# A change to a kernel

A Trainium2 kernel in raw Bass. Each change is traced through the code before it is run; then its result is given, and at the end why.

## The inputs

From the reference program:

~~~python
D_MODEL = 1024
BATCH = 1
SEQ = 256
DEPTH = 2
GRID_W = 64
CTX_LEN = 256
EPS = 1e-6
N_MOD = 6
MLA_HEADS = 4
Q_LORA = 256
KV_LORA = 128
QK_NOPE = 64
QK_ROPE = 32
V_HEAD = 64
MLA_WIDTH = MLA_HEADS * V_HEAD
MLA_SCALE = (QK_NOPE + QK_ROPE) ** -0.5
ROPE_THETA = 10000.0
Q_BLOCK = 128
SC_WIDTH = 256
SC_KERNEL = 3
SSD_HEADS = 8
SSD_HEAD_DIM = 64
SSD_WIDTH = SSD_HEADS * SSD_HEAD_DIM
SSD_GROUPS = 2
SSD_STATE = 64
SSD_CONV = 3
SSD_CHUNK = 128
SSD_GN = SSD_GROUPS * SSD_STATE
SSD_XBC = SSD_WIDTH + 2 * SSD_GN
D_MIX = MLA_WIDTH + SC_WIDTH + SSD_WIDTH
IN_MLA = Q_LORA + KV_LORA + QK_ROPE
IN_SC = 3 * SC_WIDTH
IN_SSD = SSD_WIDTH + SSD_XBC + 2 * SSD_HEADS
D_IN = IN_MLA + IN_SC + IN_SSD
D_FF = 4 * D_MODEL
HEAD_DIM = 64
PLE_DIM = 256
BLOCK = 128
N_MIXERS = 3
LN_EPS = 1e-5
DEEPNORM_ALPHA = (2 * DEPTH) ** 0.25
DEEPNORM_BETA = (8 * DEPTH) ** -0.25
A_GROUPS = ((128, 1), (512, 4), (2048, 16))
A_HEADS = D_MODEL // HEAD_DIM
A_WIDTH = A_HEADS * HEAD_DIM
def setup_inputs(seed=0):
    out = dict(first_inputs(seed))
    for name, value in second_inputs(seed + 1).items():
        if name != "x":
            out[name + "_2"] = value
    return out
def setup_inputs(seed=0):
    import zlib
    import numpy as np
    out = dict(_drawn_inputs(seed))
    spreads = {}
    factors = {'ctx': 4.209,
     'mla_q_norm': 8.0,
     'w_uq': 3.072,
     'mla_kv_norm': 8.0,
     'ssd_conv_b': 8.0,
     'ssd_d': 30.777,
     'b_sinks_2': 8.0,
     'ssd_a_log': 7.032,
     'ssd_dt_bias': 2.987,
     'ssd_norm': 3.229}
    for name, (base, spread) in spreads.items():
        noise = np.random.default_rng([zlib.crc32(name.encode()), seed]).standard_normal(out[name].shape)
        drawn = base * np.exp(spread * noise) if base else spread * noise
        out[name] = jnp.asarray(drawn.astype(out[name].dtype))
    for name, factor in factors.items():
        out[name] = (out[name] * factor).astype(out[name].dtype)
    return out
~~~

## The kernel

This version passes the check below. Parts that the changes do not touch are left out, as marked.

~~~python
import math
import numpy as np
import concourse.bass as bass
from concourse import mybir
F32 = mybir.dt.float32
F32R = mybir.dt.float32r
ALU = mybir.AluOpType
ACT = mybir.ActivationFunctionType
AX = mybir.AxisListType
P = 128
D = 1024
KC = D // P
SEQ = 256
T = 2 * SEQ
# ... lines 15 to 21 left out
MLA_HEADS, NOPE, ROPE, VH = 4, 64, 32, 64
# ... lines 23 to 32 left out
HEADS = 16
SCALE = HEAD ** -0.5
RAW_SLOTS, HALF_SLOTS = 4, 3
# ... lines 36 to 49 left out
def constants():
# ... lines 51 to 56 left out
    half = ROPE // 2
# ... lines 58 to 86 left out
class Signal:
    def __init__(self, name, sem, counts):
        self.name, self.sem, self.counts, self.n, self.mine = name, sem, counts, 0, {}
    newest = [None]
    def tick(self, *keys):
        self.n += 1
        Signal.newest[0] = self
        for k in keys:
            self.mine[k] = self.n
        return self.sem, 1
    def at(self, key):
        return self.counts[key] if self.counts is not None else 1
class Waits:
    def __init__(self, engine):
        self.engine, self.reached = engine, {}
    def wait_ge(self, signal, value):
        if value > self.reached.get(signal.name, 0):
            self.reached[signal.name] = value
            self.engine.wait_ge(signal.sem, value)
class Unit:
# ... lines 107 to 112 stand in the diff
        signals[name] = Signal(name, nc.alloc_semaphore(name), None if counts is None else counts[name])
        return signals[name]
    def so_far():
        s = Signal.newest[0]
# ... lines 117 to 161 left out
    s_ln_x = signal("ln_x")
# ... lines 163 to 185 left out
    s_o2 = signal("o2")
# ... lines 187 to 197 left out
    s_parts_g2 = signal("parts_g2")
# ... lines 199 to 201 left out
    s_pt2 = signal("pt2")
# ... lines 203 to 226 left out
    s_t2 = signal("t2")
# ... lines 228 to 247 left out
    s_ya = signal("ya")
# ... lines 249 to 253 left out
    def at(name, shape, offset, dt=F32):
        return nc.alloc_sbuf_tensor_at(name, shape, dt, offset=offset).ap()
# ... lines 256 to 272 left out
    XT = place("XT", [P, KC, T])
    ident = place("ident_sb", [P, P])
# ... lines 275 to 300 left out
    (xtok,), _ = region(R3, [("xtok", [P, 4, D])])
    (vrow,), _ = region(R5, [("vrow", [P, 3, P])])
# ... lines 303 to 306 left out
    (SQM, RSM, ROT), _ = region(o, [("SQM", [P, 2, T]), ("RSM", [P, 2, T]), ("ROT", [P, 4, SEQ])])
# ... lines 308 to 311 left out
    (SQS, RSS), _ = region(R3, [("SQS", [P, 4, T]), ("RSS", [P, 2, T])])
    (XN0, XN1, H320, H321, XN2, XN3), o = region(R5, [(n, [P, T]) for n in ("XN0", "XN1", "H320", "H321", "XN2", "XN3")])
    (SQ0, SQ1, ACC, RS), _ = region(R5 + 2 * size([P, KC, T]), [(n, [P, T]) for n in ("SQ0", "SQ1", "ACC", "RS")])
# ... lines 315 to 323 left out
    (FH, FL), _ = region(R5, [("FH", [P, KC, T], F32R), ("FL", [P, KC, T], F32R)])
    (R320, R321, FQ0, FQ1), _ = region(R5 + 2 * size([P, KC, T]), [(n, [P, T]) for n in ("R320", "R321", "FQ0", "FQ1")])
# ... lines 326 to 332 left out
    (PH, PL_), _ = region(o, [("PH", [P, 2, SEQ], F32R), ("PLo", [P, 2, SEQ], F32R)])
# ... lines 334 to 337 left out
    (V32, PJ, SQ8, YO0, YO1), _ = region(S0, [("V32", [P, KC, SEQ]), ("PJ", [P, KC, SEQ]), ("SQ8", [P, KC, SEQ])] + [(f"YO{i}", [P, D]) for i in (0, 1)])
    YO = [YO0, YO1]
    SH, RR, YA, AP_, AZ, AQ, AK, AV = [SH0, SH1], [RR0, RR1], [YA0, YA1], [AP0, AP1], [AZ0, AZ1], [AQ0, AQ1], [AK0, AK1], [AV0, AV1]
# ... lines 341 to 346 left out
    consts_in = nc.alloc_semaphore("consts_in")
    small_w_in = nc.alloc_semaphore("small_w_in")
# ... lines 349 to 365 stand in the diff
    two = [(0, P), (P, P)]
    def w_in_units(l):
        t1 = ALL if l == 0 else X
        w, x = A["w_in"][l], ("h", l, "mix")
        fm(w, 0, COL_KV, 160, [(0, P), (P, 32)], "win", (l, "kv"), x, [ALL] * 2)
        fm(w, 0, 0, 256, two, "win", (l, "q"), x, [t1] * 2)
        fm(w, 0, COL_XBC + 512, 272, two + [(256, 16)], "win", (l, "bc"), x, [ALL] * 3)
        fm(w, 0, COL_XBC, 256, two, "win", (l, "xs0"), x, [ALL] * 2)
        fm(w, 0, COL_XBC + 256, 256, two, "win", (l, "xs1"), x, [ALL] * 2)
        fm(w, 0, COL_GC, 256, two, "win", (l, "gc"), x, [t1] * 2)
        fm(w, 0, COL_VAL, 256, two, "win", (l, "val"), x, [t1] * 2)
        fm(w, 0, COL_GB, 256, two, "win", (l, "gb"), x, [t1] * 2)
        fm(w, 0, COL_Z, 256, two, "win", (l, "z0"), x, [t1] * 2)
        fm(w, 0, COL_Z + 256, 256, two, "win", (l, "z1"), x, [t1] * 2)
# ... lines 380 to 383 left out
    for l in range(LAYERS):
# ... lines 385 to 392 left out
        def filler(n):
            for _ in range(n):
                if fill:
                    ll, i = fill.pop(0)
# ... lines 397 to 422 left out
        for i in range(4):
            fm(A["w_out"][l], 0, 256 * i, 256, two, "wout", (l, i), ("y", l), [t1] * 2)
# ... lines 425 to 427 left out
        for g in range(4):
            for i in range(4):
                fm(A["w_ff1"][l], 0, g * D + 256 * i, 256, two, "ff1", (l, g, i), ("h", l, "ffn"), [t1] * 2)
            for i in range(4):
                fm(A["w_ff2"][l], g * D, 256 * i, 256, two, "ff2", (l, g, i), ("f", l, g), [t1] * 2)
        steps.append(("mod_fuse", l, "g2"))
        steps.append(("post", l, "ffn"))
# ... lines 435 to 471 stand in the diff
        steps.append(("ln", i))
        proj_unit(i, 1)
        for j in range(4):
            fm(A["ple_w_gate_2"][i], 0, 256 * j, 256, two, "gate", (i, j), ("g2", i), seq2)
# ... lines 476 to 480 left out
    N_HALF = 2 * len(units)
    mods = [u.key for u in units if u.kind == "mod"]
# ... lines 483 to 489 stand in the diff
    def half_size(u):
        return 2 * u.n if u.kind == "proj" else 4 * u.n
# ... lines 492 to 496 left out
    def vec2(name, j=0, n=1):
        a, _ = VEC2[name]
        return VT[2][:, a + j:a + j + n]
# ... lines 500 to 504 left out
        kind = u.x[0]
        if kind in ("h", "y"):
# ... lines 507 to 512 left out
    def parts2(kind, i):
        return (HA, LA_) if (kind == "y2") == (i == 1) else (YH, YL)
# ... lines 515 to 517 left out
    def _(engine):
        sp = Waits(engine)
        def load(dst, src, s):
            nc.sync.dma_start(dst, src).then_inc(s, 16)
        for j in range(2):
            load(xtok[:, j, :], A["ctx"][0, j * P:(j + 1) * P, :], consts_in)
            load(xtok[:, 2 + j, :], A["x"][0, j * P:(j + 1) * P, :], consts_in)
        n = 4
        for name, dst in (("ident", ident), ("rope", rope), ("axial", axial), ("tri", tri), ("tri_neg", tri_neg), ("last", last)):
# ... lines 527 to 530 left out
        for l in range(LAYERS):
            for name, (r, m) in VEC.items():
                src = A[name][l]
                if name in ("sc_conv_w", "ssd_conv_w"):
                    src = src.rearrange("a (b p) -> (a b) p", p=P)
                else:
                    src = src.rearrange("(a p) -> a p", p=P)
                load(vrow[r:r + m, l, :], src, consts_in)
                n += 1
        for name, (r, m) in VEC2.items():
            if name == "c":
                src = A["c"][0]
            elif name == "c_ctx":
                src = A["c_ctx"]
            else:
                src = A[name[:4] + "_2"][int(name[-1])]
# ... lines 547 to 564 left out
        for u in units:
            if u.id >= RAW_SLOTS:
                sp.wait_ge(s_lo_ready, s_lo_ready.at(2 * (u.id - RAW_SLOTS) + 1))
            for off, width, src in u.loads:
                dst = raw[u.id % RAW_SLOTS][:, off:off + width].rearrange("p (k n) -> p k n", n=u.n)
# ... lines 570 to 573 left out
            if u.kind == "aq" and u.key == (0, 0, 0):
                sp.wait_ge(s_parts2, s_parts2.at((0, KC - 1)))
                load(mask_a, A["k_mask_a"], masks_in)
                load(mask_b, A["k_mask_b"], masks_in)
                for i in range(LAYERS):
                    load(ptok[:, :, i, :], A["p_2"][i, 0].rearrange("(a p) n -> p a n", p=P), masks_in)
# ... lines 580 to 584 left out
    def _(engine):
        pe = Waits(engine)
        readers = [()] * 8
        def acquire(b, *read_by):
            for signal, key in readers[b]:
                pe.wait_ge(signal, signal.at(key))
            readers[b] = read_by
            return banks[b]
        gemm_turn = [0]
        def next_bank(tag, *read_by):
            gemm_turn[0] += 1
            bank_of[tag] = gemm_turn[0] % 3
            return acquire(gemm_turn[0] % 3, *read_by)
        def block_readers(u, bi):
            if u.kind == "win":
                return ((s_val if u.key[1] == "val" else s_u_out, u.key + (bi,)),)
            if u.kind in ("aq", "ak"):
# ... lines 602 to 604 left out
            signal = {"wout": s_y_copy, "ff1": s_relu, "ff2": s_f_add, "av": s_v2, "az": s_z2, "gate": s_sg, "out2": s_v32}[u.kind]
            return ((signal, u.key + (bi,)),)
        def mm3(o, wh, wl, xh, xl, start, stop):
# ... lines 608 to 614 stand in the diff
                pe.wait_ge(s_mod_row, s_mod_row.at(key))
                b = acquire(6, (s_mod_t, key))
# ... lines 617 to 623 stand in the diff
                for half in (0, 1):
                    s = (2 * u.id + half) % HALF_SLOTS
                    pe.wait_ge(s_lo_ready, s_lo_ready.at(2 * u.id + half))
                    for kk in range(4):
                        k = 4 * half + kk
# ... lines 629 to 631 left out
                    ins.then_inc(*s_gemm.tick(("half", 2 * u.id + half), ("blk", u.id, half)))
                mod_flush()
                pending.append(u.key)
# ... lines 635 to 641 stand in the diff
                        m = 4 * u.key[1] + 2 * half + j
                        b = next_bank((u.id, 2 * half + j), (s_pj, (u.key[0], m)))
                        for k in range(2):
                            pe.wait_ge(s_p_lo, s_p_lo.at(u.key[0]))
                            w = slice(k * 256 + j * P, k * 256 + j * P + P)
                            ins = mm3(b[:, 0:SEQ], whi[s][:, w], wlo[s][:, w], xh[:, k, :], xl[:, k, :], k == 0, k == 1)
                        keys = [("blk", u.id, 2 * half + j)] + ([("half", 2 * u.id + half)] if j == 1 else [])
                        ins.then_inc(*s_gemm.tick(*keys))
# ... lines 650 to 657 stand in the diff
                    t = u.t[bi]
                    token_major = u.kind == "av" or (u.kind == "bkv" and bi == 1)
                    if half == 0:
                        if token_major and u.kind == "bkv":
                            open_[bi] = tuple(next_bank((u.id, 1 + tt), *block_readers(u, 1 + tt)) for tt in (0, 1))
                        else:
                            open_[bi] = next_bank((u.id, bi), *block_readers(u, bi))
                    b = open_[bi]
                    for kk in range(4):
                        k = 4 * half + kk
                        pe.wait_ge(ready, ready.at(u.x[1:] + (k,)))
                        first, final = k == 0, k == KC - 1
                        if u.kind == "av":
# ... lines 671 to 689 left out
                    if bi == len(u.blocks) - 1:
                        keys.append(("half", 2 * u.id + half))
# ... lines 692 to 695 left out
        def init():
            engine.wait_ge(consts_in, 16 * CONSTS)
            pe.wait_ge(s_ones, s_ones.at(0))
            for i in range(3):
                n = VEC_ROWS if i < 2 else VEC2_ROWS
                b = next_bank(("vec", i), (s_vt, i))
                nc.tensor.transpose(b[:, 0:n], vrow[0:n, i, :], ident[0:n, 0:n]).then_inc(*s_init_t.tick(("vec", i)))
# ... lines 703 to 707 left out
        def total(summed, key, src, n, ready, ready_key, read_by):
            b = acquire(7, read_by)
            pe.wait_ge(ready, ready.at(ready_key))
            nc.tensor.matmul(b[:, 0:n], ones, src, start=True, stop=True).then_inc(*summed.tick(key))
# ... lines 712 to 837 left out
        def ssd_out(l):
            t = t_of(l)
            n = t[1] - t[0]
            for g in (0, 1):
                b = acquire(3 + g, (s_inv, ("ssd", l, g)))
# ... lines 843 to 846 left out
        def norm(l, which):
            t = ALL if which == "mix" else t_of(l)
            b = acquire(7, (s_inv, ("n", l, which)))
# ... lines 850 to 856 left out
        def att2(ih):
            i, h = ih
            G = 3 if i == 0 else 1
            buf, hl = (h // 4) % 2, h % 4
            blk, r = hl // 2, slice(64 * (hl % 2), 64 * (hl % 2) + 64)
            q = AQ[buf]
            b0 = acquire(3, (s_mx2, (ih, 0)))
            acquire(4, (s_mx2, (ih, 1)))
            acquire(5, (s_mx2, (ih, 1)))
            for g in range(G):
                pe.wait_ge(s_rope2, s_rope2.at((i, h // 4, g, "aq", blk)))
                if i == 0:
                    pe.wait_ge(s_rope2, s_rope2.at((i, h // 4, g, "ak", blk)))
                    k_ = AK[buf][r, g, blk, :]
                else:
                    pe.wait_ge(s_rope2, s_rope2.at((1, 0, "kb", 0)))
                    k_ = AK[0][r, 0, h // 8, :]
# ... lines 874 to 884 stand in the diff
            for g in range(G):
# ... lines 886 to 899 stand in the diff
                for g in range(G):
                    pe.wait_ge(s_v2, s_v2.at((i, h // 4, g, 0)))
                    pe.wait_ge(s_v2, s_v2.at((i, h // 4, g, 1)))
            else:
                pe.wait_ge(s_vb2, s_vb2.at(1))
            def v(g, kt):
                return AV[buf][:, g, kt, blk * P:blk * P + P] if i == 0 else AV[0][:, h // 8, kt, 0:P]
            for g in range(G):
                nc.tensor.matmul(b[:, 0:SEQ], v(g, 0), APT[:, g * SEQ:(g + 1) * SEQ], start=g == 0, stop=False)
# ... lines 909 to 915 stand in the diff
            b = acquire(7, (s_inv, ("ln", i)))
            for k in range(KC):
# ... lines 918 to 920 left out
        def p_split(i):
            engine.wait_ge(masks_in, 64)
            b = acquire(6, (s_p_lo, i))
            for k in range(2):
                for j in range(2):
                    ins = nc.tensor.transpose(b[:, k * SEQ + j * P:k * SEQ + (j + 1) * P], ptok[:, j, i, k * P:(k + 1) * P], ident)
            ins.then_inc(*s_p_t.tick(i))
        def out_step():
            for j in range(2):
                for k in range(KC):
                    if k % 4 == 0:
                        b = acquire(3 + k // 4, (s_out_rows, (j, k // 4)))
                    pe.wait_ge(s_x2_new, s_x2_new.at((1, k)))
                    ins = nc.tensor.transpose(b[:, (k % 4) * P:(k % 4) * P + P], XT[:, k, SEQ + j * P:SEQ + (j + 1) * P], ident)
                    if k % 4 == 3:
                        ins.then_inc(*s_out_t.tick((j, k // 4)))
# ... lines 937 to 943 stand in the diff
                mod_flush()
            elif kind == "norm":
# ... lines 946 to 963 left out
                ssd_state(*args)
            elif kind == "ssd_head":
                ssd_head(*args)
# ... lines 967 to 978 stand in the diff
                ln_sum(*args)
            elif kind == "ln":
# ... lines 981 to 984 left out
    def _(engine):
        act = Waits(engine)
        f = nc.scalar.activation
        Signal.newest[0] = None
        split_at = [0]
        def splits(upto):
            while split_at[0] <= min(upto, N_HALF - 1):
# ... lines 992 to 995 left out
                if h >= HALF_SLOTS:
                    act.wait_ge(s_gemm, s_gemm.at(("half", h - HALF_SLOTS)))
# ... lines 998 to 1002 left out
        def run_late():
            while late:
                late.pop(0)()
                act.wait_ge(*so_far())
        def bank(u, bi):
            act.wait_ge(s_gemm, s_gemm.at(("blk", u.id, bi)))
            return banks[bank_of[(u.id, bi)]]
        def square_y(l, which, m):
# ... lines 1011 to 1017 left out
            f(SQ[m % 2][:, t[0]:t[1]], YM[:, m, t[0]:t[1]], ACT.Square, scale=2 * D ** -0.5).then_inc(*s_sq.tick(("p", l, which, m)))
        xp_turn = [0]
        sh_turn = [0]
        def unit(u):
# ... lines 1022 to 1026 left out
            if kind == "mod":
# ... lines 1028 to 1030 left out
                act.wait_ge(s_gemm, s_gemm.at(("blk", u.id, 1)))
                f(mrow[n % 2][0:4, :], banks[bank_of[(u.id, 0)]][0:4, 0:256], ACT.Copy).then_inc(*s_mod_row.tick(u.key))
            elif kind == "win":
                l, part = u.key
                if part == "val":
                    return
                for bi, (c0, m) in enumerate(u.blocks):
# ... lines 1038 to 1045 left out
                    elif part in ("q", "gc", "gb"):
                        dst = {"q": QC, "gc": GC, "gb": GB}[part]
                        f(dst[:, bi, t[0]:t[1]], ps, ACT.Copy).then_inc(*key(u.key + (bi,)))
                    elif part in ("z0", "z1"):
                        f(ZS[:, 2 * int(part[1]) + bi, t[0]:t[1]], ps, ACT.Silu).then_inc(*key(u.key + (bi,)))
                    elif part == "bc" and bi == 2:
                        f(dtT[0:16, :], ps, ACT.Copy).then_inc(*key(u.key + (bi,)))
                    else:
# ... lines 1054 to 1059 left out
                        def silu(l=l, j=j, n=xp_turn[0]):
                            act.wait_ge(s_conv, s_conv.at(n))
                            f(XC[:, j, :], CV[n % 2], ACT.Silu, bias=vec(l, "ssd_conv_b", j)).then_inc(*s_xc.tick((l, j), ("n", n)))
# ... lines 1063 to 1089 left out
            elif kind in ("aq", "ak") or kind == "bkv":
# ... lines 1091 to 1100 left out
                if kind == "bkv":
                    for tt in (0, 1):
                        b = bank(u, 1)
                        b = banks[bank_of[(u.id, 1 + tt)]]
                        src = b[:, 0:P].rearrange("p (h d) -> p h d", h=2)
# ... lines 1106 to 1108 left out
            elif kind == "av":
                i, hq, g = u.key
                if hq >= 2:
                    act.wait_ge(s_o2, s_o2.at((i, 4 * (hq - 2) + 3)))
                for bi in (0, 1):
                    f(AV[hq % 2][:, g, bi, :], bank(u, bi)[:, 0:256], ACT.Copy).then_inc(*s_v2.tick(u.key + (bi,)))
            elif kind == "az":
                i, hq, g = u.key
                if hq >= 2:
                    act.wait_ge(s_ya, s_ya.at((i, 4 * (hq - 2) + 3)))
                for bi in (0, 1):
                    f(AZ[hq % 2][:, bi, :], bank(u, bi)[:, 0:SEQ], ACT.Silu).then_inc(*s_z2.tick(u.key + (bi,)))
            elif kind == "proj":
                i, part = u.key
# ... lines 1123 to 1127 left out
            elif kind == "gate":
                i, j = u.key
                for bi in (0, 1):
# ... lines 1131 to 1134 left out
                    if i == 0:
                        def part(m=m):
                            act.wait_ge(s_x2_new, s_x2_new.at((0, m)))
                            f(parts2("x2", 1)[0][:, m, :], XT[:, m, SEQ:T], ACT.Copy).then_inc(*s_x2_hi.tick((1, m)))
                        late.append(part)
        def init():
# ... lines 1141 to 1144 left out
            for k in range(KC):
                act.wait_ge(s_init_t, s_init_t.at(("x", k)))
                f(XT[:, k, :], banks[bank_of[("x", k)]], ACT.Copy).then_inc(*s_xt.tick(k))
# ... lines 1148 to 1152 left out
        def half_root(summed, key, src, dst, eps):
            act.wait_ge(summed, summed.at(key))
            f(dst, src, ACT.Abs_reciprocal_sqrt, bias=eps_c[:, eps:eps + 1]).then_inc(*s_rs.tick(key))
        def norm(l, which):
            t = ALL if which == "mix" else t_of(l)
            sl = slice(t[0], t[1])
            for k in range(KC):
# ... lines 1160 to 1165 left out
                f(SQ[k % 2][:, sl], XT[:, k, sl], ACT.Square, scale=2 * D ** -0.5).then_inc(*s_sq.tick(("n", l, which, k)))
# ... lines 1167 to 1179 left out
        def mla_norm(l):
# ... lines 1181 to 1184 left out
            act.wait_ge(s_gemm, s_gemm.at(("blk", last_win[l], 1)))
# ... lines 1186 to 1285 left out
        def att2(ih):
            i, h = ih
            G = 3 if i == 0 else 1
            c = 16 + 16 * (h % 2)
            p_ = AP_[h % 2]
            for j, (a, n) in enumerate(((0, G * P), (G * P, G * SEQ))):
                act.wait_ge(s_mx2, s_mx2.at((ih, 2 + j)))
                f(p_[:, a:a + n], p_[:, a:a + n], ACT.Exp, bias=small[:, c + 2 + j:c + 3 + j], scale=SCALE,
                  accum_out=small[:, c + 4 + j:c + 5 + j]).then_inc(*s_e2.tick((ih, j)))
# ... lines 1295 to 1301 stand in the diff
            if prev:
                act.wait_ge(s_o2, s_o2.at(prev))
            for n in range((G * 384 + 511) // 512):
# ... lines 1305 to 1316 stand in the diff
            kind, args = st[0], st[1:]
            act.wait_ge(*so_far())
            if kind == "unit":
                unit(args[0])
# ... lines 1321 to 1350 left out
            elif kind == "split2":
                for k in range(KC):
# ... lines 1353 to 1364 stand in the diff
                f(PH, banks[6].rearrange("p (k t) -> p k t", k=2), ACT.Copy).then_inc(*s_p_hi.tick(i))
            elif kind == "ln_sum":
                i = args[0]
                act.wait_ge(s_ln_total, s_ln_total.at((i, "mean")))
                f(SH[0], banks[7][:, 0:SEQ], ACT.Copy, scale=1.0 / D).then_inc(*s_ln_stat.tick((i, "mean")))
                for k in range(KC):
                    act.wait_ge(s_ln_d, s_ln_d.at((i, k)))
                    f(SQ8[:, k, :], V32[:, k, :], ACT.Square, scale=2 * D ** -0.5).then_inc(*s_ln_sq.tick((i, k)))
            elif kind == "ln":
                i = args[0]
                half_root(s_ln_total, ("ln", i), banks[7][:, 0:SEQ], SH[1], 1)
# ... lines 1376 to 1381 stand in the diff
                    for half in (0, 1):
                        act.wait_ge(s_out_t, s_out_t.at((j, half)))
                        f(YO[j][:, 512 * half:512 * half + 512], banks[3 + half], ACT.Copy).then_inc(*s_out_rows.tick((j, half)))
    @ctx_block.vector
    def _(engine):
        dve = Waits(engine)
        v = nc.vector
        Signal.newest[0] = None
        split_at = [0]
        def splits(upto):
            while split_at[0] <= min(upto, N_HALF - 1):
# ... lines 1393 to 1396 left out
                v.tensor_tensor(wlo[h % HALF_SLOTS][:, 0:n], raw[u.id % RAW_SLOTS][:, (h % 2) * n:(h % 2) * n + n],
                                whi[h % HALF_SLOTS][:, 0:n].bitcast(F32), ALU.subtract).then_inc(*s_lo_ready.tick(h))
                split_at[0] += 1
        late = []
        def run_late():
            while late:
                late.pop(0)()
# ... lines 1404 to 1407 left out
        def bank(u, bi):
            dve.wait_ge(s_gemm, s_gemm.at(("blk", u.id, bi)))
            return banks[bank_of[(u.id, bi)]]
        def rest(dst, src, hi, ready):
            v.tensor_tensor(dst, src, hi.bitcast(F32), ALU.subtract).then_inc(*ready)
# ... lines 1413 to 1422 left out
        def unit(u):
# ... lines 1424 to 1432 left out
            elif kind == "win":
                l, part = u.key
# ... lines 1435 to 1489 left out
            elif kind in ("aq", "ak", "bkv"):
                for bi in ((0, 1) if kind != "bkv" else (0,)):
# ... lines 1492 to 1494 left out
                    i, hq, g = (1, 0, 0) if kind == "bkv" else u.key
# ... lines 1496 to 1500 left out
                    if kind != "bkv":
                        if hq >= 2:
                            dve.wait_ge(s_s2, s_s2.at((i, 4 * (hq - 2) + 3)))
                        dst = (AQ if kind == "aq" else AK)[hq % 2]
                        v.tensor_tensor(dst[:, g, bi, :], RR[n % 2], SH[n % 2], ALU.add)\
                            .then_inc(*s_rope2.tick(key, ("n", n)))
                    else:
                        for kv in (0, 1):
                            for dup in (0, 1):
                                r, o = slice(64 * kv, 64 * kv + 64), slice(64 * dup, 64 * dup + 64)
                                ins = v.tensor_tensor(AK[0][o, 0, kv, :], RR[n % 2][r], SH[n % 2][r], ALU.add)
                        ins.then_inc(*s_rope2.tick(key, ("n", n)))
                    sh_turn[0] += 1
            elif kind == "out2":
                i, j = u.key
                for bi in (0, 1):
                    m = 2 * j + bi
                    v.scalar_tensor_tensor(out=V32[:, m, :], in0=XT[:, m, SEQ:T], scalar=ALPHA, in1=bank(u, bi)[:, 0:SEQ],
                                           op0=ALU.mult, op1=ALU.add).then_inc(*s_v32.tick(u.key + (bi,)))
                    def add(i=i, m=m):
                        dve.wait_ge(s_v32, s_v32.at((i, m // 2, m % 2)))
                        if m == 0:
                            ins = v.tensor_copy(RR[0], V32[:, 0, :])
                        else:
                            dve.wait_ge(s_ln_acc, s_ln_acc.at((i, "mean", m - 1)))
                            ins = v.tensor_tensor(RR[0], RR[0], V32[:, m, :], ALU.add)
                        ins.then_inc(*s_ln_acc.tick((i, "mean", m), *([(i, "mean")] if m == KC - 1 else [])))
                    late.append(add)
            elif kind == "gate":
                i, j = u.key
                for bi in (0, 1):
# ... lines 1532 to 1537 stand in the diff
                    if i == 0:
                        def part(m=m):
                            dve.wait_ge(s_x2_hi, s_x2_hi.at((1, m)))
                            dve.wait_ge(s_x2_new, s_x2_new.at((0, m)))
                            hi, lo = parts2("x2", 1)
                            rest(lo[:, m, :], XT[:, m, SEQ:T], hi[:, m, :], s_parts2.tick((1, m)))
                        late.append(part)
        def conv(l, name, j, blocks, src, dst, signal, key, s0=0):
            dve.wait_ge(s_vt, s_vt.at(l))
            w = [vec(l, name, blocks * k + j) for k in range(3)]
            chain(v.tensor_scalar(dst, src[:, s0:2, 0:256], w[0], None, ALU.mult))
            chain(v.scalar_tensor_tensor(out=dst, in0=src[:, s0:2, 1:257], scalar=w[1], in1=dst, op0=ALU.mult, op1=ALU.add))
            ins = v.scalar_tensor_tensor(out=dst, in0=src[:, s0:2, 2:258], scalar=w[2], in1=dst, op0=ALU.mult, op1=ALU.add)
# ... lines 1551 to 1555 left out
        def mod_flush(key):
            if key in flushed:
                return
            flushed.add(key)
            l, i = key
            dve.wait_ge(s_mod_col, s_mod_col.at(key))
            v.tensor_reduce(modT[l][:, 2 * i:2 * i + 2, :], banks[6][:, 0:8].rearrange("p (b h c) -> p b c h", b=2, h=2), AX.X, ALU.add)\
                .then_inc(*s_mod_t.tick(key))
        def mod_fuse(l, part):
            dve.wait_ge(s_vt, s_vt.at(l))
            a, n, last_key = {"mix": (0, 16, (l, 7)), "g1": (16, 8, (l, 11)), "ffn": (24, 16, (l, 19)), "g2": (40, 8, (l, 23))}[part]
            dve.wait_ge(s_mod_t, s_mod_t.at(last_key))
            m = modT[l][:, a:a + n, :]
            chain(v.tensor_tensor(m, m, bc(vec(l, "b_mod", a, n).unsqueeze(2), [P, n, 2]), ALU.add))
            if part in ("mix", "ffn"):
                g = vec(l, "g_pre_mix" if part == "mix" else "g_pre_ffn", 0, KC)
                v.scalar_tensor_tensor(out=fA, in0=modT[l][:, a + KC:a + 2 * KC, :], scalar=1.0, in1=bc(g.unsqueeze(2), [P, KC, 2]),
                                       op0=ALU.add, op1=ALU.mult).then_inc(*s_fused.tick((l, part)))
            else:
                g = vec(l, "g_post_mix" if part == "g1" else "g_post_ffn", 0, KC)
                v.tensor_tensor(fG, m, bc(g.unsqueeze(2), [P, KC, 2]), ALU.mult).then_inc(*s_fused.tick((l, part)))
        def refine(key, src, h, tmp, eps):
# ... lines 1578 to 1580 left out
            v.scalar_tensor_tensor(out=h, in0=tmp, scalar=3.0, in1=h, op0=ALU.add, op1=ALU.mult).then_inc(*s_inv.tick(key))
        def norm(l, which):
# ... lines 1583 to 1592 left out
            for k in range(KC):
                if k >= 4:
                    dve.wait_ge(s_hh, s_hh.at((l, which, k - 4)))
                if k % 2 == 0:
                    v.tensor_tensor(XN[k % 4][:, sl], XT[:, k, sl], RS[:, sl], ALU.mult).then_inc(*s_xn.tick((l, "n", which, k)))
# ... lines 1598 to 1626 left out
        def mla_norm(l):
# ... lines 1628 to 1630 left out
            dve.wait_ge(s_gemm, s_gemm.at(("blk", last_win[l], 1)))
# ... lines 1632 to 1684 left out
        def ssd_dt(l):
            dve.wait_ge(s_ssd_a, s_ssd_a.at((l, "dt")))
            ps = banks[3][:, 0:64].rearrange("p (c h) -> p c h", c=4)
            v.tensor_tensor(XR, ps, bc(dt_bias[:, l:l + 1, :], [P, 4, 16]), ALU.add).then_inc(*s_xr.tick(l))
# ... lines 1689 to 1755 left out
        def ssd_head(l, h):
# ... lines 1757 to 1782 left out
            if h > 0:
# ... lines 1784 to 1786 left out
                v.scalar_tensor_tensor(out=YM[r, 4 + g // 2, t0:T], in0=XC[r, g // 2, t0:T], scalar=d_skip[r, l, g // 2:g // 2 + 1],
                                       in1=banks[5 if g % 2 else 7][r, 0:T - t0], op0=ALU.mult, op1=ALU.add)\
# ... lines 1789 to 1802 left out
        def y_split(l):
# ... lines 1804 to 1806 left out
            for k in range(KC):
                dve.wait_ge(s_yh, s_yh.at((l, k)))
                rest(HL[:, k, sl], YM[:, k, sl], HH[:, k, sl], s_parts_y.tick((l, k)))
        def att2(ih):
            i, h = ih
            G = 3 if i == 0 else 1
            c = 16 + 16 * (h % 2)
            p_ = AP_[h % 2]
            mask = mask_a if i == 0 else mask_b
# ... lines 1816 to 1823 stand in the diff
                                       op0=ALU.add, op1=ALU.max, accum_out=small[:, c + j:c + j + 1])\
                    .then_inc(*s_mx2.tick((ih, j)))
            dve.wait_ge(s_mx2, s_mx2.at((ih, 1)))
            if i == 1:
                chain(v.tensor_scalar(small[:, c:c + 2], small[:, c:c + 2], sinks8[:, h:h + 1], None, ALU.max))
            v.tensor_scalar(small[:, c + 2:c + 4], small[:, c:c + 2], -SCALE, None, ALU.mult)\
                .then_inc(*s_mx2.tick((ih, 2), (ih, 3)))
            dve.wait_ge(s_e2, s_e2.at((ih, 1)))
            if i == 1:
                chain(v.tensor_tensor(small[:, c + 4:c + 6], small[:, c + 4:c + 6], small[:, c + 8:c + 10], ALU.add))
            chain(v.reciprocal(small[:, c + 6:c + 8], small[:, c + 4:c + 6]))
# ... lines 1835 to 1841 stand in the diff
            buf = (h // 4) % 2
            dve.wait_ge(s_o2, s_o2.at(ih))
            dve.wait_ge(s_z2, s_z2.at((i, h // 4, 0, blk)))
# ... lines 1845 to 1858 stand in the diff
        for at_step, st in enumerate(steps):
            kind, args = st[0], st[1:]
            dve.wait_ge(*so_far())
            if kind == "unit":
                unit(args[0])
            elif kind == "silu_c":
                dve.wait_ge(s_cs_hi, s_cs_hi.at(0))
                v.tensor_tensor(cs[:, :, 2:4], cs32.rearrange("p c k -> p k c"), cs[:, :, 0:2].bitcast(F32), ALU.subtract)\
# ... lines 1867 to 1899 left out
                y_split(*args)
            elif kind == "split2":
                for k in range(KC):
# ... lines 1903 to 1914 stand in the diff
                v.tensor_tensor(PL_, banks[6].rearrange("p (k t) -> p k t", k=2), PH.bitcast(F32), ALU.subtract)\
                    .then_inc(*s_p_lo.tick(i))
            elif kind == "ln_sum":
# ... lines 1918 to 1920 left out
                for k in range(KC):
                    v.tensor_tensor(V32[:, k, :], V32[:, k, :], SH[0], ALU.subtract).then_inc(*s_ln_d.tick((i, k)))
            elif kind == "ln":
# ... lines 1924 to 1926 left out
                hi, lo = parts2("g2", i)
                for k in range(KC + 1):
                    if k < KC:
                        v.scalar_tensor_tensor(out=V32[:, k, :], in0=V32[:, k, :], scalar=vec2(f"ln_g{i}", k), in1=SH[1],
# ... lines 1931 to 1941 stand in the diff
        Signal.newest[0] = None
        nc.gpsimd.memset(ones, 1.0).then_inc(*s_ones.tick(0))
# ... lines 1944 to 1946 left out
        for st in steps:
            kind, args = st[0], st[1:]
            pool.wait_ge(*so_far())
            if kind == "norm":
# ... lines 1951 to 1954 left out
                for k in range(1, KC, 2):
# ... lines 1956 to 1959 left out
                    nc.gpsimd.tensor_tensor(XN[k % 4][:, sl], XT[:, k, sl], RS[:, sl], ALU.mult)\
# ... lines 1961 to 1984 left out
def kernel(**inputs):
# ... lines 1986 to 1990 left out
    def program(counts):
        nc = _bacc.Bacc("TRN2", target_bir_lowering=False, num_devices=1)
        arrays, A = {}, {}
        for name in _INS:
            a = _np.ascontiguousarray(inputs[name])
            arrays[f"in_{name}_dram"] = a
            A[name] = nc.dram_tensor(f"in_{name}_dram", a.shape, _mybir.dt.from_np(a.dtype), kind="ExternalInput").ap()
        for name, a in tables.items():
            arrays[f"k_{name}_dram"] = a
            A["k_" + name] = nc.dram_tensor(f"k_{name}_dram", a.shape, _mybir.dt.from_np(a.dtype), kind="ExternalInput").ap()
        out = nc.dram_tensor("out_0_dram", (1, SEQ, D), F32, kind="ExternalOutput").ap()
        return nc, arrays, build(nc, A, out, counts)
    _, _, counts = program(None)
    nc, arrays, _ = program(counts)
    r = _run(nc, [arrays], core_ids=[0])
    return r.results[0]["out_0_dram"]
~~~

## The check

Each version is built for the chip and then run in the instruction-level simulator with its race detector on. The run must end, and the outputs must be finite and agree with the reference within bounds. A version can fail by a data race, a semaphore race, a deadlock, NaN or inf, wrong values, a read of memory that it has not written, or a refusal by the build. The simulator fills memory that was never written with NaN and refuses most reads of bytes that still belong to an earlier tile.

## Change 1, to the kernel above

~~~diff
--- before.py
+++ after.py
@@ -107,6 +107,7 @@
     def __init__(self, kind, loads, n, key, id, blocks, x, t=None):
         self.kind, self.loads, self.n, self.key, self.id = kind, loads, n, key, id
         self.blocks, self.x, self.t = blocks, x, t
+        self.first_half_done = False
 def build(nc, A, out, counts):
     signals = {}
     def signal(name):
@@ -349,17 +350,23 @@
     masks_in = nc.alloc_semaphore("masks_in")
     stored = nc.alloc_semaphore("stored")
     units, steps = [], []
-    def fm(w, rows, col, n, blocks, kind, key, x, t):
+    def fm(w, rows, col, n, blocks, kind, key, x, t, between=None):
         src = w[rows:rows + D, col:col + n].rearrange("(k p) n -> p k n", p=P)
         u = Unit(kind, [(0, 8 * n, src)], n, key, len(units), blocks, x, t)
         units.append(u)
+        unit_steps(u, between)
+    def unit_steps(u, between):
+        if between:
+            u.first_half_done = True
+            steps.append(("first_half", u))
+            between()
         steps.append(("unit", u))
-    def proj_unit(i, part):
+    def proj_unit(i, part, between=None):
         pw = A["ple_w_proj_2"][i]
         loads = [(512 * h, 512, pw[:, 512 * part + 256 * h:512 * part + 256 * h + 256].rearrange("(k p) n -> p k n", p=P)) for h in (0, 1)]
         u = Unit("proj", loads, 256, (i, part), len(units), None, ("p2", i))
         units.append(u)
-        steps.append(("unit", u))
+        unit_steps(u, between)
     def mod_units(l, a, b):
         for i in range(a, b):
             fm(A["w_mod"][l], 0, 256 * i, 256, [(0, 256)], "mod", (l, i), None, None)
@@ -435,37 +442,40 @@
     seq2 = [(0, SEQ)] * 2
     steps.append(("split2", 0))
     aw = A["a_w_in_2"][0]
-    heads_due = []
-    n_head = [0]
-    def heads(n, flush=False):
-        for _ in range(n):
-            if heads_due:
-                steps.append(("att2", heads_due.pop(0)))
+    heads = []
+    def att2_step():
+        n = len(heads)
+        i = n // (HEADS + 2)
+        h = n % (HEADS + 2)
+        heads.append(n)
+        steps.append(("att2", *((i, h - lag) if 0 <= h - lag < HEADS else None for lag in range(3))))
     for i in range(LAYERS):
         x = ("x2", i)
-        all_heads = []
-        if i == 1:
+        if i == 0:
+            for hq in range(4):
+                us = [(3 * g * D + off + 256 * hq, "a" + what, g) for g in range(3) for what, off in (("q", 0), ("k", D))]
+                us += [(9 * D + 256 * hq, "az", 0)] + [(3 * g * D + 2 * D + 256 * hq, "av", g) for g in range(3)]
+                for n, (col, kind, g) in enumerate(us):
+                    fm(aw, 0, col, 256, two, kind, (i, hq, g), x, seq2)
+                    if hq > 0 and n < 4 or hq == 3 and n >= 7:
+                        att2_step()
+            att2_step()
+            att2_step()
+        else:
             src = A["b_w_in_2"][0]
             fm(src, 0, D, 256, [(0, P), (P, P)], "bkv", (i, 0), x, seq2)
-        for hq in range(4):
-            hs = []
-            us = []
-            if i == 0:
-                for g in range(3):
-                    for what, off in (("q", 0), ("k", D), ("v", 2 * D)):
-                        us.append((aw, 3 * g * D + off + 256 * hq, "a" + what, (i, hq, g)))
-                us.append((aw, 9 * D + 256 * hq, "az", (i, hq, 0)))
-            else:
-                us = [(src, 256 * hq, "aq", (i, hq, 0)), (src, D + 256 + 256 * hq, "az", (i, hq, 0))]
-            for n, (w, col, kind, key) in enumerate(us):
-                fm(w, 0, col, 256, two, kind, key, x, seq2)
-                heads(1 if i == 0 else 2)
-            for j in range(4):
-                heads_due.append((i, 4 * hq + j))
-        heads(4)
-        steps.append(("att2_flush", i))
+            for hq in range(4):
+                fm(src, 0, 256 * hq, 256, two, "aq", (i, hq, 0), x, seq2, att2_step if hq > 0 else None)
+                if hq > 0:
+                    att2_step()
+                fm(src, 0, D + 256 + 256 * hq, 256, two, "az", (i, hq, 0), x, seq2, att2_step)
+                att2_step()
+            att2_step()
+            att2_step()
+            att2_step()
         for j in range(4):
-            fm(A["a_w_out_2" if i == 0 else "b_w_out_2"][0], 0, 256 * j, 256, two, "out2", (i, j), ("y2", i), seq2)
+            fm(A["a_w_out_2" if i == 0 else "b_w_out_2"][0], 0, 256 * j, 256, two, "out2", (i, j), ("y2", i), seq2,
+               att2_step if j == 0 else None)
         steps.append(("p_split", i))
         steps.append(("ln_sum", i))
         proj_unit(i, 0)
@@ -483,7 +493,7 @@
     mod_no = {key: n for n, key in enumerate(mods)}
     last_win = {u.key[0]: u.id for u in units if u.kind == "win"}
     mla_last = {l: (l, MLA_HEADS - 1, 1) for l in range(LAYERS)}
-    all_heads = [st[1] for st in steps if st[0] == "att2"]
+    all_heads = [st[1] for st in steps if st[0] == "att2" and st[1]]
     before_head = dict(zip(all_heads, [None] + all_heads[:-1]))
     before_head[None] = None
     mod_step = {st[1].key: n for n, st in enumerate(steps) if st[0] == "unit" and st[1].kind == "mod"}
@@ -608,7 +618,7 @@
             nc.tensor.matmul(o, wh, xh, start=start, stop=False)
             nc.tensor.matmul(o, wh, xl, start=False, stop=False)
             return nc.tensor.matmul(o, wl, xh, start=False, stop=stop)
-        pending = []
+        pending, open_ = [], {}
         def mod_flush():
             if pending:
                 key = pending.pop()
@@ -617,7 +627,7 @@
                 for j in range(2):
                     ins = nc.tensor.transpose(b[:, 4 * j:4 * j + 4], mrow[mod_no[key] % 2][0:4, j * P:(j + 1) * P], ident[0:4, 0:4])
                 ins.then_inc(*s_mod_col.tick(key))
-        def unit(u):
+        def unit(u, halves=(0, 1)):
             if u.kind == "mod":
                 b = next_bank((u.id, 0), (s_mod_row, u.key))
                 pe.wait_ge(s_cs, s_cs.at(0))
@@ -635,7 +645,7 @@
                 return
             if u.kind == "proj":
                 xh, xl = x_parts(u)
-                for half in (0, 1):
+                for half in halves:
                     s = (2 * u.id + half) % HALF_SLOTS
                     pe.wait_ge(s_lo_ready, s_lo_ready.at(2 * u.id + half))
                     for j in range(2):
@@ -650,8 +660,7 @@
                 return
             xh, xl = x_parts(u)
             ready = {"h": s_parts, "y": s_parts_y, "f": s_parts_f, "x2": s_parts2, "y2": s_parts_y2, "g2": s_parts_g2}[u.x[0]]
-            open_ = {}
-            for half in (0, 1):
+            for half in halves:
                 s = (2 * u.id + half) % HALF_SLOTS
                 pe.wait_ge(s_lo_ready, s_lo_ready.at(2 * u.id + half))
                 for bi, (c0, m) in enumerate(u.blocks):
@@ -874,11 +883,9 @@
                 nc.tensor.matmul(b0[:, g * P:(g + 1) * P], q[r, g, blk, 0:P], k_[:, 0:P], start=True, stop=True)
                 ins = nc.tensor.matmul(wide[:, g * SEQ:(g + 1) * SEQ], q[r, g, blk, P:SEQ], k_, start=True, stop=True)
             ins.then_inc(*s_s2.tick(ih))
-        def att2_pv(ih):
+        def att2_turn(ih, batches):
             i, h = ih
             G = 3 if i == 0 else 1
-            buf, hl = (h // 4) % 2, h % 4
-            blk = hl // 2
             p_ = AP_[h % 2]
             pe.wait_ge(s_p2, s_p2.at((ih, 1)))
             dst = []
@@ -886,14 +893,17 @@
                 dst += [(g * SEQ, g * P), (g * SEQ + P, G * P + g * SEQ)]
             for g in range(G):
                 dst += [(G * SEQ + g * P, G * P + g * SEQ + P)]
-            open_b = None
-            dst.sort()
-            for n, (o, src) in enumerate(dst):
-                if o % 512 == 0:
-                    open_b = acquire(6 if (o // 512) % 2 == 0 else 7, (s_pt2, (ih, o // 512)))
-                ins = nc.tensor.transpose(open_b[:, o % 512:o % 512 + P], p_[:, src:src + P], ident)
-                if o % 512 == 384 or n == len(dst) - 1:
-                    ins.then_inc(*s_t2.tick((ih, o // 512)))
+            for n in batches:
+                b = acquire(6 if n % 2 == 0 else 7, (s_pt2, (ih, n)))
+                for o, src in dst:
+                    if o // 512 == n:
+                        ins = nc.tensor.transpose(b[:, o % 512:o % 512 + P], p_[:, src:src + P], ident)
+                ins.then_inc(*s_t2.tick((ih, n)))
+        def att2_pv(ih):
+            i, h = ih
+            G = 3 if i == 0 else 1
+            buf, hl = (h // 4) % 2, h % 4
+            blk = hl // 2
             pe.wait_ge(s_pt2, s_pt2.at((ih, (G * 384 - 1) // 512)))
             b = acquire(7, (s_ya, ih))
             if i == 0:
@@ -909,7 +919,6 @@
             for g in range(G):
                 ins = nc.tensor.matmul(b[:, P:SEQ], v(g, 1), APT[:, G * SEQ + g * P:G * SEQ + (g + 1) * P], start=False, stop=g == G - 1)
             ins.then_inc(*s_o2.tick(ih))
-        due = []
         def ln_sum(i):
             total(s_ln_total, (i, "mean"), RR[0], SEQ, s_ln_acc, (i, "mean"), (s_ln_stat, (i, "mean")))
         def ln(i):
@@ -937,7 +946,9 @@
         for st in steps:
             kind, args = st[0], st[1:]
             if kind == "unit":
-                unit(args[0])
+                unit(args[0], (1,) if args[0].first_half_done else (0, 1))
+            elif kind == "first_half":
+                unit(args[0], (0,))
             elif kind == "init":
                 init()
             elif kind == "mod_flush":
@@ -967,12 +978,15 @@
             elif kind == "ssd_out":
                 ssd_out(*args)
             elif kind == "att2":
-                att2(args[0])
-                if due:
-                    att2_pv(due.pop())
-                due.append(args[0])
-            elif kind == "att2_flush":
-                att2_pv(due.pop())
+                newest, next_, oldest = args
+                if oldest:
+                    att2_pv(oldest)
+                if next_:
+                    att2_turn(next_, (0,))
+                if newest:
+                    att2(newest)
+                if next_ and next_[0] == 0:
+                    att2_turn(next_, (1, 2))
             elif kind == "p_split":
                 p_split(*args)
             elif kind == "ln_sum":
@@ -1295,7 +1309,7 @@
                 if i == 1:
                     f(small[:, c + 8 + j:c + 9 + j], sinks[:, h:h + 1], ACT.Exp, bias=small[:, c + 2 + j:c + 3 + j])\
                         .then_inc(*s_e2.tick((ih, j), (ih, "sink", j)))
-        def att2_pv(ih):
+        def att2_turn(ih):
             i, h = ih
             G = 3 if i == 0 else 1
             prev = before_head[ih]
@@ -1305,12 +1319,13 @@
                 w = min(512, G * 384 - 512 * n)
                 act.wait_ge(s_t2, s_t2.at((ih, n)))
                 f(APT[:, 512 * n:512 * n + w], banks[6 if n % 2 == 0 else 7][:, 0:w], ACT.Copy).then_inc(*s_pt2.tick((ih, n)))
+        def att2_y(ih):
+            i, h = ih
             if h % 4 == 3:
                 act.wait_ge(s_ya, s_ya.at(ih))
                 for b in (0, 1):
                     k = 2 * (h // 4) + b
                     f(parts2("y2", i)[0][:, k, :], YA[(h // 4) % 2][:, b, :], ACT.Copy).then_inc(*s_y2_hi.tick((i, k)))
-        due = []
         engine.wait_ge(consts_in, 16 * CONSTS)
         act.wait_ge(s_ones, s_ones.at(1))
         for st in steps:
@@ -1353,12 +1368,13 @@
                     act.wait_ge(s_x_new, s_x_new.at((1, "ffn", k)))
                     f(HA[:, k, :], XT[:, k, SEQ:T], ACT.Copy).then_inc(*s_x2_hi.tick((0, k)))
             elif kind == "att2":
-                att2(args[0])
-                if due:
-                    att2_pv(due.pop())
-                due.append(args[0])
-            elif kind == "att2_flush":
-                att2_pv(due.pop())
+                newest, next_, oldest = args
+                if next_:
+                    att2_turn(next_)
+                if newest:
+                    att2(newest)
+                if oldest:
+                    att2_y(oldest)
             elif kind == "p_split":
                 i = args[0]
                 act.wait_ge(s_p_t, s_p_t.at(i))
@@ -1376,6 +1392,8 @@
                 for k in range(KC):
                     act.wait_ge(s_ln_v, s_ln_v.at((i, k)))
                     f(parts2("g2", i)[0][:, k, :], V32[:, k, :], ACT.Identity, bias=vec2(f"ln_b{i}", k)).then_inc(*s_g2_hi.tick((i, k)))
+                for k in range(KC):
+                    f(XT[:, k, SEQ:T], V32[:, k, :], ACT.Identity, bias=vec2(f"ln_b{i}", k)).then_inc(*s_ln_x.tick((i, k)))
             elif kind == "out":
                 run_late()
                 for j in (0, 1):
@@ -1532,6 +1550,7 @@
                     m = 2 * j + bi
                     dve.wait_ge(s_sg, s_sg.at(u.key + (bi,)))
                     dve.wait_ge(s_pj, s_pj.at((i, m)))
+                    dve.wait_ge(s_ln_x, s_ln_x.at((i, m)))
                     v.tensor_tensor(RR[m % 2], SH[m % 2], PJ[:, m, :], ALU.mult).then_inc(*s_gmul.tick((i, m)))
                     dve.wait_ge(s_gmul, s_gmul.at((i, m)))
                     v.tensor_tensor(XT[:, m, SEQ:T], XT[:, m, SEQ:T], RR[m % 2], ALU.add).then_inc(*s_x2_new.tick((i, m)))
@@ -1816,8 +1835,9 @@
             if ih == (0, 0):
                 engine.wait_ge(masks_in, 64)
             dve.wait_ge(s_s2, s_s2.at(ih))
-            if before_head.get(before_head[ih]):
-                dve.wait_ge(s_o2, s_o2.at(before_head[before_head[ih]]))
+            if before_head[before_head[ih]]:
+                before = before_head[before_head[ih]]
+                dve.wait_ge(s_t2, s_t2.at((before, 2 if before[0] == 0 else 0)))
             parts = ((0, G * P, banks[3]), (G * P, G * SEQ, wide))
             for j, (a, n, ps) in enumerate(parts):
                 v.tensor_tensor_reduce(out=p_[:, a:a + n], in0=ps[:, 0:n], in1=mask[:, a:a + n], scale=1.0, scalar=-3e38,
@@ -1835,7 +1855,7 @@
             for j, (a, n, ps) in enumerate(parts):
                 v.tensor_scalar(p_[:, a:a + n], p_[:, a:a + n], small[:, c + 6 + j:c + 7 + j], None, ALU.mult)\
                     .then_inc(*s_p2.tick((ih, j)))
-        def att2_pv(ih):
+        def att2_y(ih):
             i, h = ih
             blk = (h % 4) // 2
             r = slice(64 * (h % 2), 64 * (h % 2) + 64)
@@ -1845,14 +1865,15 @@
             if h % 4 == 0 and h >= 8:
                 dve.wait_ge(s_y2_hi, s_y2_hi.at((i, 2 * (h // 4 - 2) + 1)))
             v.tensor_tensor(YA[buf][r, blk, :], banks[7][r, 0:SEQ], AZ[buf][r, blk, :], ALU.mult).then_inc(*s_ya.tick(ih))
+        def att2_y_low(ih):
+            i, h = ih
             if h % 4 == 3:
-                dve.wait_ge(s_ya, s_ya.at(ih))
+                buf = (h // 4) % 2
                 hi, lo = parts2("y2", i)
                 for b in (0, 1):
                     k = 2 * (h // 4) + b
                     dve.wait_ge(s_y2_hi, s_y2_hi.at((i, k)))
                     rest(lo[:, k, :], YA[buf][:, b, :], hi[:, k, :], s_parts_y2.tick((i, k)))
-        due = []
         engine.wait_ge(consts_in, 16 * CONSTS)
         dve.wait_ge(s_ones, s_ones.at(1))
         v.tensor_scalar(sinks8, sinks, 1.0 / SCALE, None, ALU.mult).then_inc(*s_cos_on.tick(0))
@@ -1903,12 +1924,13 @@
                     dve.wait_ge(s_x2_hi, s_x2_hi.at((0, k)))
                     rest(LA_[:, k, :], XT[:, k, SEQ:T], HA[:, k, :], s_parts2.tick((0, k)))
             elif kind == "att2":
-                att2(args[0])
-                if due:
-                    att2_pv(due.pop())
-                due.append(args[0])
-            elif kind == "att2_flush":
-                att2_pv(due.pop())
+                newest, next_, oldest = args
+                if oldest:
+                    att2_y(oldest)
+                if newest:
+                    att2(newest)
+                if oldest:
+                    att2_y_low(oldest)
             elif kind == "p_split":
                 i = args[0]
                 dve.wait_ge(s_p_hi, s_p_hi.at(i))
@@ -1931,11 +1953,10 @@
                                                op0=ALU.mult, op1=ALU.mult).then_inc(*s_ln_v.tick((i, k)))
                     if k > 0:
                         dve.wait_ge(s_ln_v, s_ln_v.at((i, k - 1)))
-                        v.tensor_scalar(XT[:, k - 1, SEQ:T], V32[:, k - 1, :], vec2(f"ln_b{i}", k - 1), None, ALU.add)\
-                            .then_inc(*s_ln_x.tick((i, k - 1)))
-                        dve.wait_ge(s_ln_x, s_ln_x.at((i, k - 1)))
                         dve.wait_ge(s_g2_hi, s_g2_hi.at((i, k - 1)))
-                        rest(lo[:, k - 1, :], XT[:, k - 1, SEQ:T], hi[:, k - 1, :], s_parts_g2.tick((i, k - 1)))
+                        v.scalar_tensor_tensor(out=lo[:, k - 1, :], in0=V32[:, k - 1, :], scalar=vec2(f"ln_b{i}", k - 1),
+                                               in1=hi[:, k - 1, :].bitcast(F32), op0=ALU.add, op1=ALU.subtract)\
+                            .then_inc(*s_parts_g2.tick((i, k - 1)))
     @ctx_block.gpsimd
     def _(engine):
         pool = Waits(engine)
~~~

### Trace

1. The hunks, in order.
- `Unit`, `fm`, `proj_unit` and `unit_steps`: a unit may split into `first_half`, a `between()` step and `unit`.
- Step list: a three-stage `att2` step (newest, next_, oldest), 18 steps per layer, and a new unit order q/k, az, av.
- `all_heads` skips None.
- PE: `open_` is shared, `halves` is added, `att2_turn` is split from `att2_pv`; banks 3 to 7 are touched.
- ACT: `att2_turn`, `att2_y`; `ln` now writes `XT` and ticks `s_ln_x`.
- DVE: the gate waits on `s_ln_x`; `att2` waits on `s_t2` instead of `s_o2`; `att2_y`, `att2_y_low`; `lo` is formed from `V32`.

2. Step count. Layer 0: hq=1 gives 4, hq=2 gives 4, hq=3 gives 4+3, then 2, then 1 inside out2 j=0, total 18. Layer 1: hq=0 gives 2, hq=1..3 give 4 each, then 3, then 1, total 18. This matches `HEADS + 2`. Step n has newest n, next_ n-1 and oldest n-2.

3. Layer 0 placement. Unit order per hq: aq0, ak0, aq1, ak1, aq2, ak2, az, av0, av1, av2.
- hq=1: steps 0..3 follow its first four units, and heads 0..3 use hq=0 data, which is complete.
- hq=2: steps 4..7. hq=3: steps 8..11, then steps 12, 13, 14 after av0, av1, av2.
- Step 14 has oldest 12 and needs `s_v2` (0,3,g) for all g; av2 comes just before it.
- Steps 15 and 16 follow, and step 17 sits inside out2.

4. Do buffer reuse waits point backwards?
- DVE aq at hq=2 waits `s_s2` (0,3), from step 3. At hq=3 it waits (0,7), from step 7. Both are earlier.
- ACT av at hq=2 waits `s_o2` (0,3), whose PV is in step 5, after unit n=1 and before av at n=7. At hq=3 it waits (0,7), step 9.
- ACT az at n=6 waits `s_ya` (0,3), step 5, and then (0,7), step 9.
Each wait points backwards.

5. Layer 1 placement.
- hq=0: aq, az half 0, step 0, az half 1, step 1.
- hq=1: aq half, step 2, aq, step 3, az half, step 4, az, step 5. Step 4 needs aq hq=1, which is complete. Step 2 has oldest 0 and needs az hq=0, also complete.
- hq=2: steps 6..9. The DVE aq handler follows step 6 and waits `s_s2` (1,3), step 3. Step 6 has oldest 4 and needs az hq=1, done before step 5. The ACT az handler follows step 8 and waits `s_ya` (1,3), step 5.
- hq=3: steps 10..13, with aq done before step 11, az before step 13, and oldest 12 in step 14.
- Steps 14..16 follow, and step 17 sits in out2.

6. Split units. `att2` uses only `acquire` on banks 3..7, so the `next_bank` banks in `open_` stay untouched between halves, and no other unit intervenes. out2 half 0 waits `s_parts_y2` k=0..3 (heads 3 and 7, steps 5 and 9). Half 1 needs k=7 from step 17, which precedes it. ACT and DVE have no printed `first_half` branch. The weight halves come from `splits(upto)`, whose call sites, ACT lines 1022 to 1026 and DVE lines 1424 to 1432 among them, are left out. On PE, half 0 precedes the between step, while the ACT and DVE `unit` handlers follow it. If half 2·id is split only in its own handler, PE waits on `s_lo_ready` while ACT's `att2_turn` waits on `s_t2` behind it. With `HALF_SLOTS` 3, the `s_gemm` wait of half 2·id is for half 2·id-3, so a lookahead from the previous unit is possible. The deciding lines are left out.

7. One step, checked for cycles.
- PE: pv(oldest) waits `s_pt2` of the previous step and the bank 7 readers. turn(next_,0) waits `s_p2` of the previous step. att2(newest) acquires banks 3..5 against the previous `s_mx2`. turn batch 1 acquires bank 7 against `s_ya` oldest. Batch 2 acquires bank 6 against `s_pt2` (next_,0).
- DVE: `att2_y` comes first and needs only `s_o2`, `s_z2` and an older `s_y2_hi`. Then `att2` waits `s_s2` and `s_e2`.
- ACT: turn waits `s_o2` of prev, which is oldest, then `s_t2` batches 0..2, then exp waits `s_mx2`, then `att2_y` waits `s_ya`.
- `s_mx2` needs only `s_s2` and `s_t2` of head n-2, transposed in step n-1. `att2_y_low` follows `s_e2`, and ACT's `att2_y` comes after the exp.
No cycle forms.

8. `p_` and `small`. DVE overwrites `AP_[h % 2]` after `s_t2` (before, 2) in layer 0 or (before, 0) in layer 1, the last transposes that read it. With G=3, 1152 columns give batches 0..2; with G=1, 384 columns give batch 0. For (1,0), before is (0,14) and the key 2 exists. `before_head[None]` covers (0,0). The earlier `small` readers precede `s_p2`, which precedes `s_t2`.

9. `APT` and banks. ACT's copy waits `s_o2` of prev, and pv waits the final `s_pt2`. The Trainium skill, page "PSUM — Partial Sum Buffer", states that the ScalarE queue is strict FIFO and that matmuls complete in program order, so the last count covers the earlier ones. For (1,0), prev (0,15) finished earlier. The `wait_ge(*so_far())` at each step start orders ACT's successive `APT` writes.

10. `YA`. DVE overwrites a buffer at h=8 after `s_y2_hi`. Its own `rest` read was in step 5, ordered by `so_far`. In `att2_y_low` the `s_ya` wait is gone, but `s_y2_hi` is ticked by a copy that ACT issues after `act.wait_ge(s_ya, ...)`, so the DVE write is complete by that chain.

11. `ln`. ACT writes `XT[:, k, SEQ:T]` from `V32` after the `s_ln_v` waits of its first loop. The earlier `XT` reader is the DVE out2 operation, which precedes `s_v32`, `s_ln_acc`, the total and `s_ln_v`. DVE's gate reads `XT` after the new `s_ln_x` wait. `scalar_tensor_tensor` computes (V32+b)-hi from SBUF operands starting at partition 0, after `s_ln_v` and `s_g2_hi`. The next writes over `V32`'s bytes are DVE's in layer 1, behind gate work that waited on `s_ln_x`. ACT's `Identity` with bias yields the same sum to within about 1 ULP.

12. `parts2`: y2 of layer 1 is (HA, LA_) and x2 of layer 1 is (YH, YL), so early `att2_y` writes do not meet the unit inputs. Layer 0 is the mirror case. HA as y2 of layer 1 was last read as g2 of layer 0 by the gate matmuls, which complete in PE order before `s_o2`, then `s_ya`. The mask loads follow the loads of unit aq (0,0,0), which still exists, and `masks_in` 64 is waited at (0,0).

13. Weighing. No fault follows from the printed lines. The riskiest new access is DVE's overwrite of `p_`, closed by `dve.wait_ge(s_t2, s_t2.at((before, 2 if before[0] == 0 else 0)))`. The open point is the split lookahead of step 6, where a hang would be possible, but it rests on lines that are left out. The forecast is a pass.

Verdict before the run: it passes the check (chance of passing: 62 in 100).

### Result

The version passed the check.

## Why change 1 passed

A near version deadlocked:

~~~text
DeadlockException: Deadlock detected!
simulate(): machine quiescent with 47 timeline(s) still parked — deadlock:
  core 0 I-14824: parked on SemWait { wait: SyncWait { sync_type: semaphore, id: 209, ant_name: Some("t2"), wait_mode: sem_ge_imm, wait_value: Some(41), wait_reg: None }, receive_overhead_ns: 8 }
  core 0 I-19288: parked on SemWait { wait: SyncWait { sync_type: semaphore, id: 232, ant_name: Some("z2"), wait_mode: sem_ge_imm, wait_value: Some(7), wait_reg: None }, receive_overhead_ns: 7 }
[cut]
~~~

From that version to this one:

~~~diff
--- before.py
+++ after.py
@@ -455,9 +455,10 @@
             for hq in range(4):
                 us = [(3 * g * D + off + 256 * hq, "a" + what, g) for g in range(3) for what, off in (("q", 0), ("k", D))]
-                us += [(3 * g * D + 2 * D + 256 * hq, "av", g) for g in range(3)] + [(9 * D + 256 * hq, "az", 0)]
+                us += [(9 * D + 256 * hq, "az", 0)] + [(3 * g * D + 2 * D + 256 * hq, "av", g) for g in range(3)]
                 for n, (col, kind, g) in enumerate(us):
                     fm(aw, 0, col, 256, two, kind, (i, hq, g), x, seq2)
-                    if hq > 0 and n < 4 or hq == 3 and n >= 6:
+                    if hq > 0 and n < 4 or hq == 3 and n >= 7:
                         att2_step()
+            att2_step()
             att2_step()
         else:
~~~

The pass rests on where `att2_step()` falls among the layer 0 units at hq=3. The rule comes from the code: a step's waits on a unit's result must be met by units issued before it. Step 14 has oldest (0,12). There `att2_pv` waits on `s_v2` for `(i, h // 4, g, ...)` and DVE's `att2_y` waits on `s_z2.at((i, h // 4, 0, blk))`. With az at n=6 and `hq == 3 and n >= 7`, steps 12, 13 and 14 follow av0, av1 and av2, so everything is issued.

The near version placed az at n=9 and used `n >= 6`, so step 14 came before az of hq=3. The message has I-19288 parked on "z2" at 7: two ticks per az unit make 7 the key (0,3,0,0), wanted by `att2_y` for head 12. I-14824 waits on "t2" at 41: three ticks per head make 41 head 13, batch 1, likely ACT's `att2_turn`. PE issues that batch only after `acquire(7)` sees `s_ya` of head 12, which DVE ticks after "z2" 7. The az matmuls and `Silu` stand behind those parked instructions, closing the cycle. By reading, it would hang a chip too (not run).

The trace in hindsight. Steps 3 and 7 decided it: step 3 placed steps 12, 13 and 14 after av0, av1 and av2 with az already issued, and step 7 listed the `s_z2` and `s_ya` waits. Step 3 named only `s_v2` as the need of step 14, not `s_z2` (0,3,0,0), the wait that hung the near version; step 13 ranked the `p_` overwrite as riskiest instead. Step 6 rested on left-out `splits(upto)` call sites; the simulator pass shows that split units do not hang there.

To carry over. When a software-pipelined attention step is interleaved with GEMM units in one shared step list, list every semaphore the oldest stage waits on, on every engine, and, for each that a GEMM unit produces, confirm that this unit is issued earlier in the list, above all for the last head group.
